# A change to a kernel

A Trainium2 kernel in raw Bass. Each change is traced through the code before it is run; then its result is given, and at the end why.

## The inputs

From the reference program:

~~~python
D_MODEL = 1024
BATCH = 1
SEQ = 512
DEPTH = 1
HGRN_KDIM = 128
HGRN_VDIM = 128
HGRN_HEADS = D_MODEL // HGRN_KDIM
HGRN_WIDTH = HGRN_HEADS * HGRN_KDIM
GLA_CHUNK = 64
SG_CHUNK = 128
SG_GROUP_CH = 128
SG_GROUPS = D_MODEL // SG_GROUP_CH
SG_WIDTH = SG_GROUPS * SG_GROUP_CH
IN_SPLITS = (HGRN_WIDTH, HGRN_WIDTH, HGRN_WIDTH, HGRN_WIDTH, HGRN_WIDTH,
             SG_WIDTH, SG_WIDTH, SG_WIDTH, D_MODEL, D_MODEL)
IN_WIDTH = 5 * HGRN_WIDTH + 3 * SG_WIDTH + 2 * D_MODEL
RMS_EPS = 1e-6
LN_EPS = 1e-5
LB_FLOOR = 1e-20
DEPTH_2 = 2
GRID_W = 64
CTX_LEN = 256
N_MIXERS = 2
BLK = 128
WINDOW = 128
ROPE_BASE = 10000.0
EPS = 1e-6
NEG_INF = -1e30
A_HEADS = 16
A_KV_HEADS = 4
A_GROUP = A_HEADS // A_KV_HEADS
A_HEAD_DIM = 64
A_WIDTH = A_HEADS * A_HEAD_DIM
A_KV_WIDTH = A_KV_HEADS * A_HEAD_DIM
A_IN = A_WIDTH + 2 * A_KV_WIDTH + A_WIDTH
B_HEADS = 16
B_NOPE = 64
B_ROPE = 32
B_V = 64
B_Q_RANK = 256
B_KV_RANK = 128
B_WIDTH = B_HEADS * B_V
_drawn_inputs = setup_inputs
def setup_inputs(seed=0):
    out = dict(first_inputs(seed))
    for name, value in second_inputs(seed + 1).items():
        if name != "x":
            out[name + "_2"] = value
    return out
def setup_inputs(seed=0):
    import zlib
    import numpy as np
    out = dict(_drawn_inputs(seed))
    spreads = {}
    factors = {'gnorm_w': 3.68,
     'ln_w': 5.623,
     'ln_b': 8.0,
     'b_s': 3.073,
     'norm_g_0_2': 8.0,
     'ada_b_0_2': 3.962,
     'a_sinks_0_2': 8.0,
     'norm_g_1_2': 8.0,
     'ada_b_1_2': 5.299,
     'b_q_norm_1_2': 8.0,
     'b_kv_norm_1_2': 8.0}
    for name, (base, spread) in spreads.items():
        noise = np.random.default_rng([zlib.crc32(name.encode()), seed]).standard_normal(out[name].shape)
        drawn = base * np.exp(spread * noise) if base else spread * noise
        out[name] = __import__('jax').numpy.asarray(drawn.astype(out[name].dtype))
    for name, factor in factors.items():
        out[name] = (out[name] * factor).astype(out[name].dtype)
    return out
~~~

## The kernel

This version passes the check below. Parts that the changes do not touch are left out, as marked.

~~~python
import concourse.bass as bass
from concourse import mybir
from contextlib import ExitStack
F32 = mybir.dt.float32
F32R = mybir.dt.float32r
U8 = mybir.dt.uint8
ACT = mybir.ActivationFunctionType
ALU = mybir.AluOpType
AX = mybir.AxisListType
P = 128
D = 1024
KT = D // P
S = 512
NT = S // P
C = 256
HEADS = 8
PAIRS = HEADS // 2
GCH = 8
STRIP = 256
RMS_EPS = 1e-6
LN_EPS = 1e-5
# ... lines 22 to 30 stand in the diff
B_QK = B_NOPE + B_ROPE
ALL = C + S
NC = C // P
BLK = 128
NEG_INF = -1e30
EPS = 1e-6
class Phase:
    def __init__(self, before, iters, strips, counted=True):
        self.iters, self.strips = iters, strips
        self.split = [i for i, s in enumerate(strips) if s != "ada"]
        self.n0 = before.n0 + before.iters * len(before.strips) if before else 0
# ... lines 42 to 46 left out
        self.last = before.strips[-2:] if before else ()
# ... lines 48 to 55 left out
    def j(self, s):
        return sum(i < s and i not in self.split for i in range(len(self.strips)))
    def a(self, it, s):
        m = len(self.strips) - len(self.split)
        return m * it + (self.a0 + sum(i < s and i not in self.split for i in range(len(self.strips))))
def block_kernel(nc, t):
    ctx = ExitStack()
    with ctx:
        place = {"at": (nc.sbuf_base + 63) // 64 * 64}
        def at(name, shape, dtype, offset):
            return nc.alloc_sbuf_tensor_at(name, shape, dtype, offset=offset)
        def region(nbytes):
            start = place["at"]
            place["at"] += (nbytes + 31) // 32 * 32
            assert place["at"] <= nc.sbuf_usable_end, place["at"] - nc.sbuf_usable_end
            return start
        KB = 1024
        r_raw, r_w = region(16 * KB), region(32 * KB)
        r_h, r_ya, r_yb = region(32 * KB), region(32 * KB), region(32 * KB)
# ... lines 75 to 102 left out
        r_s = region(20 * KB)
# ... lines 104 to 115 left out
        ident = at("ident", [P, P], F32, region(512))
# ... lines 117 to 129 left out
        sin_a = at("sin_a", [P, S], F32, r_s + 18 * KB)
        mask_a = at("mask_a", [P, C + 3 * BLK], F32, r_s + 16 * KB)
        q_sk = [at(f"q_sk{n}", [P, A_GROUP, ALL], F32R, r_h + 12 * KB * n) for n in range(2)]
        kh_sk = [at(f"kh_sk{n}", [P, ALL], F32R, r_yb + 6 * KB * n) for n in range(2)]
        kl_sk = [at(f"kl_sk{n}", [P, ALL], F32R, r_yb + 6 * KB * n + 3 * KB) for n in range(2)]
        PROB = C + 3 * BLK
        prob = [at(f"prob{n}", [P, PROB], F32, b + 4 * PROB * i) for n, (b, i) in enumerate(
            [(r_h + 24 * KB, 0), (r_h + 24 * KB, 1), (r_h + 24 * KB, 2), (r_w + 8 * KB, 0), (r_w + 8 * KB, 1),
             (r_w + 8 * KB, 2), (r_w + 24 * KB, 0), (r_w + 24 * KB, 1)])]
        pT = [at(f"pT{n}", [P, S], F32, r_tmp + 2 * KB * n) for n in range(4)]
        A_QUADS = A_KV * (NC + NT)
        m_neg = at("m_neg", [P, 4 * A_QUADS], F32, r_s + 16 * KB + 4 * PROB)
        p_sum = at("p_sum", [P, 4 * A_QUADS], F32, r_s + 16 * KB + 4 * PROB + 384)
        m_raw = at("m_raw", [P, 4 * A_QUADS], F32, r_s + 16 * KB + 4 * PROB + 768)
        r_inv = at("r_inv", [P, 4 * A_QUADS], F32, r_s + 16 * KB + 4 * PROB + 1152)
        e_sink = at("e_sink", [P, 4 * A_QUADS], F32, r_w + 31 * KB)
        r_bc = [at(f"r_bc{n}", [P, A_GROUP, A_HD], F32, r_w + 29 * KB + KB * n) for n in range(2)]
        o_gated = [at(f"o_gated{n}", [P, 2, P], F32, r_ya + 30 * KB + KB * n) for n in range(2)]
        sink_neg = at("sink_neg", [P, A_HEADS], F32, r_w + 31 * KB + 512)
        a_hi6 = at("a_hi6", [P, 6, ALL], F32R, r_yb + 12 * KB)
# ... lines 150 to 187 left out
        lb_raw = at("lb_raw", [P, 2, HEADS], F32, region(64))
        lb_exp = at("lb_exp", [P, 2, HEADS], F32, region(64))
        lb_sum = at("lb_sum", [P, 2, HEADS], F32, region(64))
        lb_soft = at("lb_soft", [P, 2, HEADS], F32, region(64))
        lb = at("lb", [P, 2, HEADS], F32, region(64))
        lb_floor = at("lb_floor", [P, 2, HEADS], F32, region(64))
        lb_rest = at("lb_rest", [P, 2, HEADS], F32, region(64))
# ... lines 195 to 201 stand in the diff
        sink8 = at("sink8", [P, A_HEADS], F32, region(64))
        mods = at("mods", [P, 2, KT], F32, region(64))
        a_small = at("a_small", [P, 2, 8], F32, region(64))
        ps = ctx.enter_context(nc.psum_tensor("ps", [P, 8, S], F32))
        def sem(name):
            return ctx.enter_context(nc.semaphore(name))
        s_raw = [sem("s_raw0"), sem("s_raw1")]
        s_hi = sem("s_hi")
# ... lines 210 to 216 stand in the diff
        s_const = sem("s_const")
        s_ones = sem("s_ones")
        s_vt = sem("s_vt")
        s_setup = sem("s_setup")
# ... lines 221 to 280 left out
        s_aqh = sem("s_aqh")
        s_aql = sem("s_aql")
# ... lines 283 to 289 stand in the diff
        s_apl = sem("s_apl")
# ... lines 291 to 296 stand in the diff
        s_arow = sem("s_arow")
        s_agh = sem("s_agh")
# ... lines 299 to 320 left out
        IN = {n: i * D for i, n in enumerate(
# ... lines 322 to 327 left out
        heads = Phase(None, PAIRS, HEAD_STRIPS)
        gates = Phase(heads, GCH // 2, GATE_STRIPS)
        merge = Phase(gates, KT // 2, MERGE_STRIPS)
# ... lines 331 to 368 left out
        def _(sp):
            sp.dma_start(x_tok[:, :, :], t["x"][0, :, :].rearrange("(n p) d -> p n d", p=P)).then_inc(s_x, 16)
            sp.dma_start(ident[:, :], t["ident"]).then_inc(s_const, 16)
# ... lines 372 to 377 left out
            def load(ph, it, s, src):
                n = ph.n(it, s)
                if s >= 2 or ph.last or not (isinstance(it, int) and it == 0):
# ... lines 381 to 383 left out
                    if kinds[0] == "ada":
                        sp.wait_ge(s_ada, ph.a(it, s) - (2 - splits) + 1)
                    else:
                        sp.wait_ge(s_lo, ph.k(it, s) - splits + 1)
                for dst, part in src:
                    sp.dma_start(dst, part).then_inc(s_raw[s % 2], 16 * (2 // len(src)))
            def heads_it(it):
                for s, kind in enumerate(HEAD_STRIPS):
# ... lines 392 to 394 left out
                    src = (ada0 if kind == "ada" else w_in)[:, :, bass.ds(c, STRIP)]
# ... lines 396 to 414 left out
            def merge_it(it):
                c, ca = it * STRIP, 2 * it * STRIP
                for s, kind in enumerate(MERGE_STRIPS):
                    if kind == "ada":
                        src = ada1[:, :, bass.ds(ca + (4 + merge.j(s)) * STRIP, STRIP)]
                    elif kind in ("ma", "mb"):
                        src = w_in[:, :, bass.ds(c + IN[kind], STRIP)]
                    else:
                        src = (wpa if kind == "pa" else wpb)[:, :, bass.ds(c, STRIP)]
# ... lines 424 to 439 left out
            sp.dma_start(sink8[:, :], t["a_sinks_0_2"].partition_broadcast(P)).then_inc(s_taba, 16)
# ... lines 441 to 450 left out
            sp.dma_start(mask_a[:, :], t["mask_a"]).then_inc(s_mska, 16)
# ... lines 452 to 455 left out
            for g in range(1, A_KV):
                for half in range(2):
                    low, up_ = slice(half * A_HD, (half + 1) * A_HD), slice((1 - half) * A_HD, (2 - half) * A_HD)
                    sp.wait_ge(s_aql, 2 * (g - 1) + half + 1)
                    dst = q_sk[g % 2][:, :, :].rearrange("p (m h) s -> p m h s", h=2)[up_, :, half, :]
                    sp.dma_start(dst.bitcast(F32), q_all[low, 2 * g:2 * g + 2, :]).then_inc(s_aqd, 16)
# ... lines 462 to 482 left out
        def _(act):
            def hi(ph, it, s, used=None):
# ... lines 485 to 490 left out
                nc.scalar.activation(w_hi[:, ph.w(s), :], raw[:, s % 2, :], ACT.Copy).then_inc(s_hi, 1)
            act.wait_ge(s_lbx, 1)
            nc.scalar.activation(lb_exp[:, :, :], lb_raw[:, :, :], ACT.Exp).then_inc(s_lbx, 1)
            for k in range(KT):
                act.wait_ge(s_xt, k + 1)
                nc.scalar.activation(xT[:, k, :], ps[:, k % 2, :], ACT.Copy).then_inc(s_xe, 1)
# ... lines 497 to 500 left out
            hi(heads, 0, 0)
            act.wait_ge(s_ms, 1)
            nc.scalar.activation(tmp[:, 3, :], tmp[:, 2, :], ACT.Sqrt).then_inc(s_rs, 1)
            for k in range(KT):
                act.wait_ge(s_h, k + 1)
                nc.scalar.activation(h_hi[:, k, :], tmp[:, k % 2, :], ACT.Copy).then_inc(s_hh, 1)
# ... lines 507 to 519 stand in the diff
                        hi(heads, it, heads.split[x + 1])
                    else:
                        hi(heads, it + 1, 0)
                    for j in range(2):
# ... lines 524 to 526 left out
                        act.wait_ge(s_proj, heads.t(it, s) + j + 1)
                        bank, a, b = ps[:, j, :], tmp[:, 2 * j, :], tmp[:, 2 * j + 1, :]
                        if kind != "i" and not (first and s == 0):
                            act.wait_ge(s_free, heads.t(it, s) + j - 1)
                        if kind == "v":
                            nc.scalar.activation(a, bank, ACT.Square).then_inc(s_sig, 1)
                            act.wait_ge(s_pre, 2 * it + j + 1)
                            nc.scalar.activation(a, b, ACT.Sigmoid).then_inc(s_sig, 1)
                        elif kind in ("ff", "fb"):
                            nc.scalar.activation(a, bank, ACT.Sigmoid)
# ... lines 537 to 542 stand in the diff
                    act.wait_ge(s_y, g + 1)
                    nc.scalar.activation(kf[:, :, :], kf_new[:, :, :], ACT.Copy)
                    nc.scalar.activation(kb[:, :, :], kb_new[:, :, :], ACT.Copy).then_inc(s_kcopy, 1)
                    act.wait_ge(s_gla, 12 * g + 1)
                    nc.scalar.activation(a_diag[:, :, :, :].rearrange("p h n s -> p (h n s)"),
                                         ps[:, 2:4, :].rearrange("p a s -> p (a s)"), ACT.Copy).then_inc(s_gcp_act, 1)
                if tt == 7:
                    act.wait_ge(s_gla, 12 * g + 9)
                    nc.scalar.activation(a_128[:, :, :, :].rearrange("p h n s -> p (h n s)"),
                                         ps[:, 2:4, :].rearrange("p a s -> p (a s)"), ACT.Copy).then_inc(s_gcp_act, 1)
                if tt == 8:
                    act.wait_ge(s_gla, 12 * g + 10)
                    nc.scalar.activation(a_256[:, :, :, :].rearrange("p h n s -> p (h n s)"),
                                         ps[:, 2:6, :].rearrange("p a s -> p (a s)"), ACT.Copy).then_inc(s_gcp_act, 1)
# ... lines 557 to 560 left out
                    act.wait_ge(s_gms, g + 1)
                    nc.scalar.activation(qb[:, :, :], kf[:, :, :], ACT.Sqrt).then_inc(s_grs, 1)
# ... lines 563 to 571 stand in the diff
            g_last = PAIRS - 1
            for g in range(GCH):
                it, s = g // 2, 2 * (g % 2)
                for j in range(2):
# ... lines 576 to 586 left out
                    if tt >= 12:
                        act.wait_ge(s_y, PAIRS + 1)
                        for k in (2 * (tt - 12), 2 * (tt - 12) + 1):
                            nc.scalar.activation(ya_hi[:, k, :], y_a[:, k, :], ACT.Copy).then_inc(s_yah, 1)
                    act.wait_ge(s_proj, gates.t(it, s) + j + 1)
                    if j == 0:
                        act.wait_ge(s_free, gates.t(it, s) - 1)
                        nc.scalar.activation(tmp[:, 0, :], ps[:, 0, :], ACT.Square).then_inc(s_sigg, 1)
                        act.wait_ge(s_preg, g + 1)
                        nc.scalar.activation(tmp[:, 0, :], tmp[:, 1, :], ACT.Sigmoid).then_inc(s_sigg, 1)
# ... lines 597 to 608 stand in the diff
                        hi(merge, it, merge.split[x + 1])
                    else:
                        hi(merge, it + 1, 0)
                    if kind in ("ma", "mb"):
                        for j in range(2):
# ... lines 614 to 619 stand in the diff
            act.wait_ge(s_proj, outs.t0)
            for k in range(KT):
                act.wait_ge(s_m, k // 2 + 1)
                nc.scalar.activation(h_hi[:, k, :], merged[:, k, :], ACT.Copy).then_inc(s_mh, 1)
            act.wait_ge(s_yal, KT)
            for k in range(KT):
                act.wait_ge(s_xt, KT + k + 1)
                nc.scalar.activation(xT[:, k, :], ps[:, 2 + k % 4, :], ACT.Copy).then_inc(s_xe, 1)
# ... lines 628 to 630 left out
            for k in range(KT):
                act.wait_ge(s_ct, k + 1)
                nc.scalar.activation(xcT[:, k, :], ps[:, 6 + k % 2, 0:C], ACT.Copy).then_inc(s_ctx, 1)
# ... lines 634 to 653 left out
            def parts(hi_of):
                for k, (dst, src) in enumerate(hi_of):
                    cnt["h"] += 1
                    act.wait_ge(s_nh, cnt["h"])
                    nc.scalar.activation(dst, src, ACT.Copy).then_inc(s_nhh, 1)
# ... lines 659 to 695 left out
            def exps(u, x, prob, src, scale, small):
                act.wait_ge(s_neg, u + 1)
                n = src.shape[-1]
                nc.scalar.activation(prob[:, x % 2, 0:n], src, ACT.Exp, bias=small[:, x % 2, 1:2], scale=scale,
                                     accum_out=small[:, x % 2, 2:3]).then_inc(s_exp, 1)
            def turned(u, x, n, pT):
# ... lines 702 to 705 left out
                nc.scalar.activation(pT[:, x % 2, 0:w], ps[:, 4, 0:w], ACT.Copy).then_inc(s_cpa, 1)
            def a_stage(g, piece):
                if piece == 0:
                    if g >= 2:
                        act.wait_ge(s_asc, 4 * (NC + NT) * (g - 1))
                    nc.scalar.activation(kh_sk[g % 2][:, :], k_all[:, g, :], ACT.Copy).then_inc(s_akh, 1)
                else:
                    half = piece - 1
                    heads_of = q_sk[g % 2][:, :, :].rearrange("p (m h) s -> p m h s", h=2)
                    r = slice(half * A_HD, (half + 1) * A_HD)
# ... lines 716 to 724 stand in the diff
                if c >= 4:
                    act.wait_ge(s_apv, c - 3)
                nc.scalar.activation(pT[c % 4][:, :], ps[:, 4, :], ACT.Copy).then_inc(s_aph, 1)
            def a_split(g):
                act.wait_ge(s_akl, A_KV)
                act.wait_ge(s_aout, (NC + NT) * (g + 1))
                for k in (2 * g, 2 * g + 1):
                    nc.scalar.activation(a_hi(k), q_all[:, k, :], ACT.Copy).then_inc(s_agh, 1)
# ... lines 733 to 735 left out
            for x in range(A_QUADS + 1):
# ... lines 737 to 742 left out
                if x < A_QUADS:
                    u = 4 * x
                    act.wait_ge(s_asum, x + 1)
                    nc.scalar.activation(e_sink[:, u:u + 4], e_sink[:, u:u + 4], ACT.Exp).then_inc(s_asink, 1)
# ... lines 747 to 752 left out
            act.wait_ge(s_atr, FIRST[A_QUADS])
# ... lines 754 to 798 left out
            for k in range(KT):
                cnt["h"] += 1
                act.wait_ge(s_nh, cnt["h"])
                nc.scalar.activation(ya_hi[:, k, :], pair(k)[:, 0:S], ACT.Copy).then_inc(s_nhh, 1)
# ... lines 803 to 806 left out
            for n in range(NT):
                for h in range(2):
                    x = 2 * n + h
                    act.wait_ge(s_ft, x + 1)
                    nc.scalar.activation(out_tok[:, n, h * S:(h + 1) * S], ps[:, 4 + x % 2, :], ACT.Copy).then_inc(s_fe, 1)
        @block.gpsimd
        def _(pool):
            def lo(ph, it, s):
# ... lines 815 to 820 stand in the diff
                pool.wait_ge(s_hh, k + 1)
                nc.gpsimd.tensor_tensor(h_lo[:, k, :], tmp[:, k % 2, :], h_hi[:, k, :].bitcast(F32),
                                        ALU.subtract).then_inc(s_hl, 1)
            for s in heads.split[1:]:
                lo(heads, 0, s)
            with pool.Fori(1, PAIRS) as it:
                for s in heads.split:
                    lo(heads, it, s)
            lo(gates, 0, 0)
            pool.wait_ge(s_lnp, 48)
            for n in range(NT):
# ... lines 832 to 834 left out
                nc.gpsimd.tensor_tensor(vs[:, n, :], vs[:, n, :], ln_b_all[:, :], ALU.add).then_inc(s_vs, 1)
# ... lines 836 to 862 left out
            def low(parts):
# ... lines 864 to 888 left out
                                        ALU.subtract).then_inc(s_akl, 1)
            def q_low(g, half):
                heads_of = q_sk[g % 2][:, :, :].rearrange("p (m h) s -> p m h s", h=2)
                r = slice(half * A_HD, (half + 1) * A_HD)
                pool.wait_ge(s_aqh, 2 * g + half + 1)
                pool.wait_ge(s_abc, (NC + NT) * (g - 1) + half + 2)
                for m in range(2):
                    q = q_all[r, 2 * g + m, :]
                    last = nc.gpsimd.tensor_tensor(q, q, heads_of[r, m, half, :].bitcast(F32), ALU.subtract)
                last.then_inc(s_aql, 1)
            def a_spread(x):
# ... lines 900 to 905 stand in the diff
                nc.gpsimd.tensor_copy(r_bc[x % 2][:, :, :], r_inv[:, 4 * x:4 * x + 4].unsqueeze(2).to_broadcast([P, A_GROUP, A_HD])).then_inc(s_abc, 1)
            def a_split(g):
# ... lines 908 to 916 stand in the diff
                        k_low(g + 1)
                    elif i <= 2:
                        q_low(g + 1, i - 1)
                elif 1 <= i <= 3:
# ... lines 921 to 945 left out
        def _(dve):
            v = nc.vector
            chain = {"n": 0}
            def link(ins):
                chain["n"] = chain["n"] + 1
                ins.then_inc(s_dve, 1)
                dve.wait_ge(s_dve, chain["n"])
# ... lines 953 to 961 left out
            link(v.tensor_tensor(lb[:, :, :], lb_soft[:, :, :], lb_soft[:, :, :], ALU.subtract))
            link(v.tensor_scalar(lb_floor[:, :, :], lb[:, :, :], LB_FLOOR, None, ALU.max))
            link(v.tensor_scalar(lb_rest[:, :, :], lb[:, :, :], -1.0, 1.0, ALU.mult, ALU.add))
            dve.wait_ge(s_sqm, KT)
            link(v.tensor_scalar(tmp[:, 3, :], ps[:, 2, :], 1.0 / D, RMS_EPS, ALU.mult, ALU.add))
            v.reciprocal(tmp[:, 2, :], tmp[:, 3, :]).then_inc(s_ms, 1)
            dve.wait_ge(s_rs, 1)
            for k in range(KT):
                if k >= 2:
                    dve.wait_ge(s_hl, k - 1)
# ... lines 972 to 979 stand in the diff
                v.tensor_tensor(qf[:, :, :], q_new[:, :, :], f_f[:, :, :], ALU.mult)
                v.tensor_tensor(qb[:, :, :], q_new[:, :, :], f_b[:, :, :], ALU.mult).then_inc(s_gprep, 1)
            def gla_double(g, l):
# ... lines 983 to 987 left out
                else:
                    src = tot_a if l % 2 == 0 else tot_b
# ... lines 990 to 1008 left out
            def gla_keep(g, l):
                bank = 2 + 2 * (l % 2)
                v.copy_predicated(a_diag[:, :, :, :].rearrange("p h n s -> p (h n) s"),
                                  masks[:, l - 1, :].unsqueeze(1).to_broadcast([P, 2 * NT, P]),
                                  ps[:, bank:bank + 2, :].rearrange("p a (n s) -> p (a n) s", s=P)).then_inc(s_gcp_dve, 1)
            def gla_norm(g):
                dve.wait_ge(s_gla, 12 * g + 12)
                v.tensor_scalar(kb[:, :, :], ps[:, 4:6, :], 1.0 / P, RMS_EPS, ALU.mult, ALU.add).then_inc(s_gcp_dve, 1)
# ... lines 1017 to 1022 left out
                v.tensor_tensor(y_a[:, bass.ds(2 * g, 2), :], kb[:, :, :], g_a[:, :, :], ALU.mult).then_inc(s_y, 1)
                dve.wait_ge(s_y, g + 2)
            def head_tiles(it, first):
                g = it - 1
                sig = 12 * it
                for x, s in enumerate(heads.split):
                    kind = HEAD_STRIPS[s]
                    for j in range(2):
# ... lines 1031 to 1043 left out
                        bank, a, b = ps[:, j, :], tmp[:, 2 * j, :], tmp[:, 2 * j + 1, :]
# ... lines 1045 to 1049 left out
                        elif kind == "ga":
                            sig += 1
                            dve.wait_ge(s_sig, sig)
                            v.tensor_tensor(g_a[:, j, :], bank, a, ALU.mult).then_inc(s_free, 1)
                        elif kind == "v":
                            sig += 1
                            dve.wait_ge(s_sig, sig)
                            v.tensor_scalar(b, a, GELU_B, GELU_A, ALU.mult, ALU.add).then_inc(s_dve, 1)
                            link_at(it, 2 * j + 1)
                            v.tensor_tensor(b, b, bank, ALU.mult).then_inc(s_pre, 1)
                            sig += 1
                            dve.wait_ge(s_sig, sig)
                            v.tensor_tensor(vs[:, 2 * j:2 * j + 2, bass.ds(it * STRIP, STRIP)],
                                            bank.rearrange("p (n c) -> p n c", c=STRIP),
                                            a.rearrange("p (n c) -> p n c", c=STRIP), ALU.mult).then_inc(s_free, 1)
                        elif kind == "i":
                            dve.wait_ge(s_proj, heads.t(it, s) + j + 1)
                            v.tensor_copy(v_tok[:, 2 * j:2 * j + 2, :],
                                          bank.rearrange("p (n c) -> p n c", c=STRIP)).then_inc(s_free, 1)
# ... lines 1069 to 1075 left out
                    if kind == "fb":
                        dve.wait_ge(s_free, heads.t(it, s) + 2)
                        v.tensor_tensor(k_sum[:, :, :], kf_new[:, :, :], kb_new[:, :, :], ALU.add).then_inc(s_ks, 1)
# ... lines 1079 to 1138 left out
            def merge_dve(it):
                for x, s in enumerate(merge.split):
                    for j in range(2):
                        col = bass.ds(2 * it + j, 1)
                        if x in (0, 2):
                            dve.wait_ge(s_sigm, 4 * it + x + j + 1)
                            dve.wait_ge(s_free, merge.t(it, s) + j)
                            dve.sem_inc(s_free, 1)
                        elif x == 1:
                            dve.wait_ge(s_proj, merge.t(it, s) + j + 1)
                            v.tensor_tensor(merged[:, col, :], ps[:, j, :], tmp[:, j, :], ALU.mult).then_inc(s_free, 1)
                        else:
                            dve.wait_ge(s_proj, merge.t(it, s) + j + 1)
                            v.tensor_tensor(tmp[:, 2 + j, :], ps[:, j, :], tmp[:, 2 + j, :], ALU.mult).then_inc(s_dve, 1)
                            dve.wait_ge(s_dve, 2 * it + base_m + j + 1)
                            v.tensor_tensor(merged[:, col, :], merged[:, col, :], tmp[:, 2 + j, :], ALU.add).then_inc(s_free, 1)
                dve.wait_ge(s_free, merge.t(it, 4) + 2)
# ... lines 1156 to 1159 left out
            def residual(tiles):
                for k in tiles:
                    dve.wait_ge(s_xe, KT + k + 1)
                    dve.wait_ge(s_proj, outs.t0 + k + 1)
                    v.tensor_tensor(xT[:, k, :], xT[:, k, :], ps[:, k % 2, :], ALU.add).then_inc(s_free, 1)
# ... lines 1165 to 1189 left out
            dve.wait_ge(s_adaev, 24)
            ada_a = modulation(0, "norm_g_0_2")
            done = {"h": 0}
            def modulate(x, n, a, o, root, rootw):
                for k in range(KT):
# ... lines 1195 to 1197 left out
                    v.tensor_scalar(tmp[:, k % 2, 0:n], tmp[:, k % 2, 0:n], mods[:, o, k:k + 1], a[:, 0, k, o:o + 1],
                                    ALU.mult, ALU.add).then_inc(s_nh, 1)
# ... lines 1200 to 1234 left out
            for j in range(2):
                dve.wait_ge(s_proj, a_kv.t(0, 1) + j + 1)
                dst = va[:, NC:NC + NT, :] if j == 0 else va[:, 0:NC, :]
                src = ps[:, 2 * j:2 * j + (2, 1)[j], :].rearrange("p a s -> p (a s)").rearrange("p (n c) -> p n c", c=STRIP)
                v.tensor_copy(dst, src).then_inc(s_free, 1)
# ... lines 1240 to 1247 left out
            def a_max(x, h):
                g, i = QUADS[x]
                n = P * len(BLOCKS[x])
                u = 4 * x + h
                dve.wait_ge(s_asc, u + 1)
# ... lines 1253 to 1277 stand in the diff
                    dve.wait_ge(s_apv, c - 3)
# ... lines 1279 to 1287 stand in the diff
                dve.wait_ge(s_apv, FIRST[x + 1])
                gate = g_ctx[:, 2 * g:2 * g + 2, i * P:(i + 1) * P] if i < NC else g_lat[:, 2 * g:2 * g + 2, (i - NC) * P:(i - NC + 1) * P]
                dve.wait_ge(s_arow, x + 1)
                bank = ps[:, 6 + x % 2, :].rearrange("p (a m q) -> p a m q", a=2, m=2)
                link(v.tensor_tensor(o_gated[x % 2][:, :, :], bank[:, 0], gate, ALU.mult))
                v.tensor_tensor(q_all[:, 2 * g:2 * g + 2, i * P:(i + 1) * P], bank[:, 1], o_gated[x % 2][:, :, :],
# ... lines 1294 to 1309 left out
            def weighed(u, x, dst):
                dve.wait_ge(s_pv, u + 1)
                v.tensor_scalar(dst, ps[:, 6, 0:A_HD], a_small[:, x % 2, 6:7], None, ALU.mult).then_inc(s_oo, 1)
# ... lines 1313 to 1316 left out
            for half in range(2):
                low, up_ = slice(half * A_HD, (half + 1) * A_HD), slice((1 - half) * A_HD, (2 - half) * A_HD)
                dve.wait_ge(s_aqh, half + 1)
# ... lines 1320 to 1343 left out
            for k in range(KT):
# ... lines 1345 to 1347 left out
                v.scalar_tensor_tensor(xcT[:, k, :], ps[:, 2 * j + 1, 0:C], ada_a[:, 2, k, 1:2], xcT[:, k, :],
                                       ALU.mult, ALU.add).then_inc(s_free, 1)
# ... lines 1350 to 1409 left out
            for x in range(len(units) + 2):
                u = x
                if x < len(units):
                    dve.wait_ge(s_sc, u + 1)
                    src = ps[:, 2 * (x % 2):2 * (x % 2) + 2, :].rearrange("p a s -> p (a s)")[:, 0:ALL]
# ... lines 1415 to 1431 left out
            for k in range(KT):
                dve.wait_ge(s_proj, b_out.t0 + k + 1)
                v.scalar_tensor_tensor(x1T[:, k, :], ps[:, k % 2, :], ada_b[:, 2, k, 0:1], x1T[:, k, :],
                                       ALU.mult, ALU.add).then_inc(s_free, 1)
# ... lines 1436 to 1440 left out
        def _(pe):
# ... lines 1442 to 1445 left out
            nc.tensor.transpose(ps[:, 3, 0:VROWS], vec_rows[0:VROWS, :], ident[0:VROWS, 0:VROWS]).then_inc(s_vt, 1)
# ... lines 1447 to 1461 left out
            def project(ph, it, s, j, tok, xh=h_hi, xl=h_lo, ready=None):
# ... lines 1463 to 1475 left out
                else:
                    c = slice(j * P, (j + 1) * P)
                    for k in range(KT):
                        if ready:
                            pe.wait_ge(ready[0], ready[1] + k + 1)
                        mm(ps[:, j, :], wh[:, k, c], xh[:, k, :], start=(k == 0), stop=False)
# ... lines 1482 to 1501 stand in the diff
                    pe.wait_ge(s_y, g + 1)
# ... lines 1503 to 1506 left out
                elif step <= 7:
# ... lines 1508 to 1540 left out
                elif step == 10:
                    pe.wait_ge(s_gcp_act, 3 * g + 3)
                    for h in range(2):
                        for n in range(NT):
# ... lines 1545 to 1548 left out
                            for i, (m, a) in enumerate(att):
# ... lines 1550 to 1554 left out
                last.then_inc(s_gla, 1)
            def head_tiles(it, first):
# ... lines 1557 to 1564 stand in the diff
                        project(heads, it, s, j, kind in ("v", "i"), ready=(s_hl, 0) if first and tt == 0 else None)
                        if not first:
                            if tt == 0:
# ... lines 1568 to 1573 stand in the diff
            def mix(g):
                if g == 0:
                    pe.wait_ge(s_vs, NT)
                    pe.wait_ge(s_wst, 2)
                    pe.wait_ge(s_adaev, gates.a0)
# ... lines 1579 to 1583 left out
            for g in range(GCH):
                it, s = g // 2, 2 * (g % 2)
                for j in range(2):
# ... lines 1587 to 1589 left out
                    if tt <= 10:
                        gla(PAIRS - 1, tt + 1)
# ... lines 1592 to 1599 stand in the diff
                for s, kind in enumerate(MERGE_STRIPS):
                    if kind == "ada":
# ... lines 1602 to 1607 stand in the diff
            for k in range(KT):
                if k >= 4:
                    pe.wait_ge(s_xe, KT + k - 3)
                for n in range(NT):
                    last = nc.tensor.transpose(ps[:, 2 + k % 4, n * P:(n + 1) * P], x_again[:, n, k * P:(k + 1) * P], ident[:, :])
# ... lines 1613 to 1615 left out
            def norm(src_tiles, n, banks=(2,)):
                for k in range(src_tiles):
                    cnt["sq"] += 1
                    pe.wait_ge(s_nsq, cnt["sq"])
                    for b, w in zip(banks, n):
                        src = (tmp[:, k % 2, :] if len(banks) == 1 else
# ... lines 1622 to 1630 left out
            pe.wait_ge(s_adaev, 24)
# ... lines 1632 to 1888 left out
def tables():
# ... lines 1890 to 1896 left out
    def rotary(dim, heads, ahead=0):
# ... lines 1898 to 1907 left out
    mask_a = np.zeros((P, C + 3 * BLK), np.float32)
# ... lines 1909 to 1928 left out
~~~

## The check

Each version is built for the chip and then run in the instruction-level simulator with its race detector on. The run must end, and the outputs must be finite and agree with the reference within bounds. A version can fail by a data race, a semaphore race, a deadlock, NaN or inf, wrong values, a read of memory that it has not written, or a refusal by the build. The simulator fills memory that was never written with NaN and refuses most reads of bytes that still belong to an earlier tile. The race detector takes semaphore waits and drains, with what follows from them, as order. Queue order serves between TensorE's matmuls and transposes, except in the row-tile case below; on another engine it does not order a compute instruction's write after an earlier compute instruction's read, whatever the distance. It also counts as data races, when nothing orders them, two engines on one PSUM bank and 32-partition quadrant, reads included; two matmuls from different row tiles of one tiling mode into one bank and quadrant; and two Pool instructions in which different Q7 cores both read or both write the same 16 partitions, the cores being counted from each operand's start partition. A wait on an engine's compute instruction covers its earlier compute instructions. Most reads of SBUF or PSUM bytes last written under another tensor's name are refused, padding included.

## Change 1, to the kernel above

~~~diff
--- before.py
+++ after.py
@@ -22,9 +22,9 @@
 LB_FLOOR = 1e-20
 GELU_A = 2.0 * 0.7978845608028654
 GELU_B = GELU_A * 0.044715
-HEAD_STRIPS = ("q", "v", "ff", "ada", "fb", "i", "ga", "ada")
+HEAD_STRIPS = ("q", "v", "ff", "ada", "fb", "i", "ada", "ga")
 GATE_STRIPS = ("u|gb", "ada", "u|gb", "ada")
-MERGE_STRIPS = ("ma", "pa", "ada", "mb", "pb", "ada")
+MERGE_STRIPS = ("ma", "pa", "ada", "mb", "ada", "pb")
 OUT_STRIPS = ("o", "o")
 A_HEADS, A_KV, A_HD, A_GROUP = 16, 4, 64, 4
 B_HEADS, B_NOPE, B_ROPE, B_V, B_QR, B_KVR = 16, 64, 32, 64, 256, 128
@@ -195,7 +195,11 @@
         ada = at("ada", [P, 96], F32, region(384))
         c_sig = at("c_sig", [P, 2, KT], F32, region(64))
         c_raw = cols("c_2").tensor[:, ROW["c_2"][0]:ROW["c_2"][0] + 16].rearrange("p (o k) -> p o k", o=2)
-        cT = at("cT", [P, KT, 2], F32, region(64))
+        cT = at("cT", [P, 2 * KT + 32], F32, region(192))
+        ada_sb = [at(f"ada_sb{n}", [P, STRIP], F32, b) for n, b in enumerate((r_s + 10 * KB, r_yb + 4 * KB, r_s + 16 * KB))]
+        def ada_mid(ph, it, s):
+            return ada_sb[0 if ph is heads else 1 if ph is gates and it == 0 else 2]
+        pick2 = at("pick2", [P, 2], F32, region(32))
         v_stat = at("v_stat", [P, NT, 2], F32, r_mv)
         v_rstd = at("v_rstd", [P, NT], F32, r_mv + 32)
         v_bn = at("v_bn", [P, 2, 6], F32, r_mv + 64)
@@ -210,7 +214,10 @@
         s_lo = sem("s_lo")
         s_proj = sem("s_proj")
         s_ada = sem("s_ada")
+        s_adasb = sem("s_adasb")
+        s_adasum = sem("s_adasum")
         s_adaev = sem("s_adaev")
+        s_czero = sem("s_czero")
         s_free = sem("s_free")
         s_sig = sem("s_sig")
         s_pre = sem("s_pre")
@@ -283,7 +290,6 @@
         s_aqd = sem("s_aqd")
         s_asc = sem("s_asc")
         s_amax = sem("s_amax")
-        s_aneg = sem("s_aneg")
         s_aexp = sem("s_aexp")
         s_atr = sem("s_atr")
         s_aph = sem("s_aph")
@@ -291,6 +297,7 @@
         s_apv = sem("s_apv")
         s_aout = sem("s_aout")
         s_asink = sem("s_asink")
+        s_asums = sem("s_asums")
         s_ainv = sem("s_ainv")
         s_asum = sem("s_asum")
         s_abc = sem("s_abc")
@@ -507,13 +514,18 @@
             act.wait_ge(s_wst, 1)
             nc.scalar.activation(wsT[:, :, :].rearrange("p g s -> p (g s)"), ps[:, 4:6, :].rearrange("p a s -> p (a s)"), ACT.Copy).then_inc(s_wst, 1)
             nc.scalar.activation(c_sig[:, :, :], c_raw, ACT.Sigmoid).then_inc(s_setup, 1)
+            def ada_part(ph, it, s, bank):
+                act.wait_ge(s_ada, ph.a(it, s) + 1)
+                nc.scalar.activation(ada_mid(ph, it, s)[:, :], ps[:, bank, 0:STRIP], ACT.Copy).then_inc(s_adasb, 1)
+            def ada_out(ph, it, s, bank):
+                act.wait_ge(s_adasum, ph.a(it, s) + 1)
+                nc.scalar.activation(ada[:, bass.ds(4 * ph.a(it, s), 4)], ps[:, bank, STRIP:STRIP + 4],
+                                     ACT.Copy).then_inc(s_adaev, 1)
             def head_tiles(it, first):
                 sig = 13 * it
                 for s, kind in enumerate(HEAD_STRIPS):
                     if kind == "ada":
-                        act.wait_ge(s_ada, heads.a(it, s) + 1)
-                        nc.scalar.activation(ada[:, bass.ds(4 * heads.a(it, s), 4)],
-                                             ps[:, 6 + heads.j(s), 0:4], ACT.Copy).then_inc(s_adaev, 1)
+                        ada_part(heads, it, s, 6 + heads.j(s))
                         continue
                     x = heads.split.index(s)
                     if x + 1 < NSPLIT_H:
@@ -537,6 +549,8 @@
                             nc.scalar.activation(b, bank, ACT.Sigmoid, scale=-1.0).then_inc(s_sig, 1)
                         elif kind in ("q", "ga"):
                             nc.scalar.activation(a, bank, ACT.Sigmoid).then_inc(s_sig, 1)
+                        if j == 0 and s in (4, 7):
+                            ada_out(heads, it, s - 1, 6 + heads.j(s - 1))
             def gla_act(g, tt):
                 if tt == 0:
                     act.wait_ge(s_ks, g + 1)
@@ -563,9 +577,6 @@
             head_tiles(0, True)
             with act.Fori(1, PAIRS) as it:
                 head_tiles(it, False)
-            def ada_out(ph, it, s, bank):
-                act.wait_ge(s_ada, ph.a(it, s) + 1)
-                nc.scalar.activation(ada[:, bass.ds(4 * ph.a(it, s), 4)], ps[:, bank, 0:4], ACT.Copy).then_inc(s_adaev, 1)
             def split_y(g):
                 act.wait_ge(s_yb, g + 1)
                 nc.scalar.activation(yb_hi[:, g, :], tmp[:, 3, :], ACT.Copy).then_inc(s_ybh, 1)
@@ -597,12 +608,15 @@
                     else:
                         act.wait_ge(s_free, gates.t(it, s))
                         nc.scalar.activation(tmp[:, 2, :], ps[:, 1, :], ACT.Sigmoid).then_inc(s_sigg, 1)
-                ada_out(gates, it, s + 1, 6)
+                    if j == 0 and g:
+                        ada_out(gates, (g - 1) // 2, 2 * ((g - 1) % 2) + 1, 6)
+                ada_part(gates, it, s + 1, 6)
             split_y(GCH - 1)
+            ada_out(gates, gates.iters - 1, 3, 6)
             def merge_act(it):
                 for s, kind in enumerate(MERGE_STRIPS):
                     if kind == "ada":
-                        ada_out(merge, it, s, 7 - merge.j(s))
+                        ada_part(merge, it, s, 7 - merge.j(s))
                         continue
                     x = merge.split.index(s)
                     if x < 3:
@@ -614,6 +628,10 @@
                             act.wait_ge(s_proj, merge.t(it, s) + j + 1)
                             act.wait_ge(s_free, merge.t(it, s) + j - 1)
                             nc.scalar.activation(tmp[:, x + j, :], ps[:, j, :], ACT.Sigmoid).then_inc(s_sigm, 1)
+                            if j == 1 and s == 3:
+                                ada_out(merge, it, 2, 7)
+                    elif s == 5:
+                        ada_out(merge, it, 4, 6)
             act.wait_ge(s_ybl, GCH)
             with act.Fori(0, merge.iters) as it:
                 merge_act(it)
@@ -716,9 +734,9 @@
                     nc.scalar.activation(heads_of[r, :, half, :], q_all[r, 2 * g:2 * g + 2, :], ACT.Copy).then_inc(s_aqh, 1)
             def a_exp(x, h):
                 u, n = 4 * x + h, P * len(BLOCKS[x])
-                act.wait_ge(s_aneg, 2 * x + h // 2 + 1)
+                act.wait_ge(s_amax, u + 1)
                 p = prob[u % 8][:, 0:n]
-                nc.scalar.activation(p, p, ACT.Exp, bias=m_neg[:, u:u + 1], scale=float(A_HD) ** -0.5,
+                nc.scalar.activation(p, p, ACT.Exp, bias=m_neg[:, u:u + 1], scale=-1.0,
                                      accum_out=p_sum[:, u:u + 1]).then_inc(s_aexp, 1)
             def a_even(c):
                 act.wait_ge(s_atr, c + 1)
@@ -815,6 +833,7 @@
                 pool.wait_ge(s_hi, ph.k(it, s) + 1)
                 nc.gpsimd.tensor_tensor(w_lo[:, ph.w(s), :], raw[:, s % 2, :], w_hi[:, ph.w(s), :].bitcast(F32),
                                         ALU.subtract).then_inc(s_lo, 1)
+            nc.gpsimd.memset(cT[:, :], 0.0).then_inc(s_czero, 1)
             nc.gpsimd.memset(ones[:, :], 1.0).then_inc(s_ones, 1)
             lo(heads, 0, 0)
             for k in range(KT):
@@ -900,6 +919,10 @@
                 g, i = divmod(x, NC + NT)
                 if i == 3 and g + 1 < A_KV:
                     pool.wait_ge(s_aql, 2 * (g + 1))
+                u = 4 * x
+                pool.wait_ge(s_aexp, u + 4)
+                pool.wait_ge(s_asink, x + 1)
+                nc.gpsimd.tensor_tensor(r_inv[:, u:u + 4], p_sum[:, u:u + 4], e_sink[:, u:u + 4], ALU.add).then_inc(s_asums, 1)
                 pool.wait_ge(s_ainv, x + 1)
                 if x >= 2:
                     pool.wait_ge(s_arow, x - 1)
@@ -908,9 +931,17 @@
                 for k in (2 * g, 2 * g + 1):
                     pool.wait_ge(s_agh, k + 1)
                     nc.gpsimd.tensor_tensor(a_lo[:, k, :], q_all[:, k, :], a_hi(k).bitcast(F32), ALU.subtract).then_inc(s_agl, 1)
+            def a_sinks(x):
+                u, g = 4 * x, x // (NC + NT)
+                pool.wait_ge(s_amax, u + 4)
+                nc.gpsimd.tensor_tensor(e_sink[:, u:u + 4], m_neg[:, u:u + 4], sink8[:, A_GROUP * g:A_GROUP * (g + 1)],
+                                        ALU.add).then_inc(s_asum, 1)
             k_low(0)
+            a_sinks(0)
             for x in range(A_QUADS):
                 a_spread(x)
+                if x + 1 < A_QUADS:
+                    a_sinks(x + 1)
                 g, i = divmod(x, NC + NT)
                 if g + 1 < A_KV:
                     if i == 0:
@@ -972,8 +1003,11 @@
                 v.scalar_tensor_tensor(tmp[:, k % 2, :], xT[:, k, :], cols("norm_w")[:, k:k + 1], tmp[:, 3, :],
                                        ALU.mult, ALU.mult).then_inc(s_h, 1)
             dve.wait_ge(s_setup, 1)
-            v.tensor_tensor(cT[:, :, :].rearrange("p k o -> p o k"), c_raw, c_sig[:, :, :],
+            dve.wait_ge(s_czero, 1)
+            v.tensor_tensor(cT[:, 0:2 * KT].rearrange("p (k o) -> p o k", o=2), c_raw, c_sig[:, :, :],
                             ALU.mult).then_inc(s_setup, 1)
+            pairs = ident[:, :].rearrange("p (q r) -> p r q", r=32)[:, 0:2, :]
+            v.tensor_reduce(pick2[:, :], pairs, AX.X, ALU.add).then_inc(s_setup, 1)
             def flat(x):
                 return x[:, :, :].rearrange("p h s -> p (h s)")
             def gla_init(g):
@@ -1253,25 +1287,16 @@
                 if x >= 2 and h == 0:
                     dve.wait_ge(s_atr, FIRST[x - 1])
                 src = ps[:, 2 * (u % 2):2 * (u % 2) + 2, :].rearrange("p a s -> p (a s)")[:, 0:n]
-                out, peak = prob[u % 8][:, 0:n], m_raw[:, u:u + 1]
+                out, low, sink = prob[u % 8][:, 0:n], m_neg[:, u:u + 1], sink_neg[:, A_GROUP * g + h:A_GROUP * g + h + 1]
                 if i == NC:
                     mk = bass.AP(tensor=mask_a[:, :].tensor, offset=mask_a[:, :].offset,
                                  ap=[mask_a[:, :].ap[0], [C + BLK, 2], [1, C]])
                     v.tensor_tensor_reduce(out=out.rearrange("p (a b) -> p a b", a=2), in0=src.rearrange("p (a b) -> p a b", a=2),
-                                           in1=mk, scale=1.0, scalar=NEG_INF, op0=ALU.add, op1=ALU.max,
-                                           accum_out=peak).then_inc(s_amax, 1)
+                                           in1=mk, scale=-float(A_HD) ** -0.5, scalar=sink, op0=ALU.add, op1=ALU.min,
+                                           accum_out=low).then_inc(s_amax, 1)
                 else:
-                    v.tensor_tensor_reduce(out=out, in0=src, in1=mask_a[:, 0:n], scale=1.0, scalar=NEG_INF,
-                                           op0=ALU.add, op1=ALU.max, accum_out=peak).then_inc(s_amax, 1)
-                if h % 2:
-                    dve.wait_ge(s_amax, u + 1)
-                    v.scalar_tensor_tensor(m_neg[:, u - 1:u + 1], m_raw[:, u - 1:u + 1], -float(A_HD) ** -0.5,
-                                           sink_neg[:, A_GROUP * g + h - 1:A_GROUP * g + h + 1], ALU.mult,
-                                           ALU.min).then_inc(s_aneg, 1)
-                if h == 3:
-                    dve.wait_ge(s_aneg, 2 * x + 2)
-                    v.tensor_tensor(e_sink[:, u - 3:u + 1], m_neg[:, u - 3:u + 1], sink8[:, A_GROUP * g:A_GROUP * (g + 1)],
-                                    ALU.add).then_inc(s_asum, 1)
+                    v.tensor_tensor_reduce(out=out, in0=src, in1=mask_a[:, 0:n], scale=-float(A_HD) ** -0.5, scalar=sink,
+                                           op0=ALU.add, op1=ALU.min, accum_out=low).then_inc(s_amax, 1)
             def a_odd(c):
                 dve.wait_ge(s_atr, c + 1)
                 if c >= 4:
@@ -1279,9 +1304,7 @@
                 v.tensor_copy(pT[c % 4][:, :], ps[:, 5, :]).then_inc(s_apl, 1)
             def a_inverse(x):
                 u = 4 * x
-                dve.wait_ge(s_aexp, u + 4)
-                dve.wait_ge(s_asink, x + 1)
-                link(v.tensor_tensor(r_inv[:, u:u + 4], p_sum[:, u:u + 4], e_sink[:, u:u + 4], ALU.add))
+                dve.wait_ge(s_asums, x + 1)
                 v.reciprocal(r_inv[:, u:u + 4], r_inv[:, u:u + 4]).then_inc(s_ainv, 1)
             def a_done(x):
                 g, i = QUADS[x]
@@ -1482,20 +1505,22 @@
                         mm(ps[:, j, :], wh[:, k, c], xl[:, k, :], start=False, stop=False)
                         last = mm(ps[:, j, :], wl[:, k, c], xh[:, k, :], start=False, stop=(k == KT - 1))
                 last.then_inc(s_proj, 1)
-            def ada_strip(ph, it, s, bank=None):
+            def ada_strip(ph, it, s, bank):
                 a = ph.a(it, s)
                 pe.wait_ge(s_raw[s % 2], 16 * ph.n(it, s) + 32 - 16 * (s % 2))
-                if bank == 6:
+                if not (isinstance(a, int) and a < 1):
                     pe.wait_ge(s_adaev, a)
-                elif not (isinstance(a, int) and a < 2):
-                    pe.wait_ge(s_adaev, a - 1)
-                bank = 6 + ph.j(s) if bank is None else bank
                 w = k_of(raw, s % 2)
+                for k in range(KT):
+                    q = k % 4 * 32
+                    last = mm(ps[q:q + 32, bank, 0:STRIP], cT[:, 2 * k:2 * k + 32], w[:, k, :], start=(k < 4), stop=(k >= 4))
+                last.then_inc(s_ada, 1)
+            def ada_sum(ph, it, s, bank):
+                pe.wait_ge(s_adasb, ph.a(it, s) + 1)
                 for m in range(2):
-                    for k in range(KT):
-                        last = mm(ps[:, bank, 2 * m:2 * m + 2], w[:, k, m * P:(m + 1) * P], cT[:, k, :],
-                                  start=(k == 0), stop=(k == KT - 1))
-                last.then_inc(s_ada, 1)
+                    last = mm(ps[:, bank, STRIP + 2 * m:STRIP + 2 * m + 2], ada_mid(ph, it, s)[:, m * P:(m + 1) * P], pick2[:, :],
+                              start=True, stop=True)
+                last.then_inc(s_adasum, 1)
             def gla(g, step):
                 if step == 0:
                     pe.wait_ge(s_ks, g + 1)
@@ -1557,8 +1582,8 @@
                 for s, kind in enumerate(HEAD_STRIPS):
                     if kind == "ada":
                         if first and s == 3:
-                            pe.wait_ge(s_setup, 2)
-                        ada_strip(heads, it, s)
+                            pe.wait_ge(s_setup, 3)
+                        ada_strip(heads, it, s, 6 + heads.j(s))
                         continue
                     for j in range(2):
                         tt = 2 * heads.split.index(s) + j
@@ -1568,6 +1593,8 @@
                                 gla(it - 1, 0)
                             if tt <= 10:
                                 gla(it - 1, tt + 1)
+                        if j == 0 and s in (4, 7):
+                            ada_sum(heads, it, s - 1, 6 + heads.j(s - 1))
             head_tiles(0, True)
             with pe.Fori(1, PAIRS) as it:
                 head_tiles(it, False)
@@ -1592,8 +1619,10 @@
                     project(gates, it, s, j, False)
                     if j == 0 and g:
                         mix(g - 1)
+                        ada_sum(gates, (g - 1) // 2, 2 * ((g - 1) % 2) + 1, 6)
                 ada_strip(gates, it, s + 1, 6)
             mix(GCH - 1)
+            ada_sum(gates, gates.iters - 1, 3, 6)
             pe.wait_ge(s_yal, KT)
             pe.wait_ge(s_ybl, GCH)
             with pe.Fori(0, merge.iters) as it:
@@ -1602,6 +1631,8 @@
                         ada_strip(merge, it, s, 7 - merge.j(s))
                         continue
                     for j in range(2):
+                        if j == 1 and s in (3, 5):
+                            ada_sum(merge, it, s - 1, 7 - merge.j(s - 1))
                         x_hi, x_lo = {"pa": (ya_hi, ya_lo), "pb": (yb_hi, yb_lo)}.get(kind, (h_hi, h_lo))
                         project(merge, it, s, j, False, x_hi, x_lo)
             pe.wait_ge(s_x2, 16)
~~~

### Trace

1. Hunks in order.
- The last "ada" strip moves: heads s=3 and s=6 (was 7), merge s=2 and s=4 (was 5).
- `cT` becomes flat [P, 48]. New `ada_sb[0..2]` at `r_s + 10 KB`, `r_yb + 4 KB`, `r_s + 16 KB`, 1 KiB each. New `pick2`.
- New semaphores `s_adasb`, `s_adasum`, `s_czero`, `s_asums`; `s_aneg` goes.
- ACT: `ada_part` copies PSUM columns 0:256 to `ada_mid`; `ada_out` copies columns 256:260 to `ada`; new call sites in heads, gates, merge.
- ACT `a_exp` waits on `s_amax`, scale -1.
- Pool: memset of `cT`; the `r_inv` add and the `e_sink` add move from DVE to Pool.
- DVE: writes `cT[:, 0:16]`, builds `pick2`; `a_max` reduces with min straight into `m_neg`.
- PE: `ada_strip` writes four 32-partition column tiles; `ada_sum` folds them; the `s_setup` wait goes to 3.

2. Ada arithmetic. For k=0..7, q = 0,32,64,96,0,32,64,96. The stationary `cT[:, 2k:2k+32]` ends at column 46 of 48, all written by the memset. Output rows q and q+1 hold tile k for o=0,1; `start=(k < 4)` opens each quadrant once and k+4 accumulates. The Trainium skill, "PSUM — Partial Sum Buffer", states that groups in different quadrants of a bank are independent and that column tiles may share a bank. `pick2[p, r]` sums `ident[p, 32q + r]`, so it is 1 at p = 32q + r and 0 on the junk rows, which are finite. `ada_sum` therefore adds the four quadrants. Its second `start=True` clears bits, not data, and nothing accumulates later. The values agree.

3. `cT` and `pick2` ordering. DVE waits `s_czero` 1 before its write. `s_setup`: ACT gives 1, the DVE `cT` write 2, the reduce 3; PE waits 3. The last two increments come from one engine. `ident` is read by DVE after `s_sqm`, which follows PE work on `xT`, itself made by transposes with `ident`. Closed.

4. Strip parity. `raw` slot is `s % 2`. Heads ada s=6 now uses slot 0, "ga" s=7 slot 1. `load` chooses `s_ada` or `s_lo` from `kinds`; lines 381 to 383 are left out, and `Phase.last` follows the tuples. The printed formula `ph.a(it, s) - (2 - splits) + 1`: for load s=5 after ada s=3, the two strips before are ada and fb, splits=1, a(0,5)=1, wait 1: correct. For next trip s=0, the strips before are ada and ga, splits=1, a(1,0)=2, wait 2: correct. `s_ada` still rises after the matmuls that read `raw`.

5. Heads, bank use. a = 2·it (bank 6, s=3), 2·it+1 (bank 7, s=6). `ada_strip(a)` waits `s_adaev >= a`, so every earlier `ada_out` has finished, and with it `ada_sum(a-1)`, the reader of `ada_mid`. `ada_part(a)` waits `s_ada` a+1, `ada_sum` waits `s_adasb` a+1, `ada_out` waits `s_adasum` a+1. Each bank passes PE, ACT, PE, ACT in a chain. In the `Fori` body a is not an int and the wait is taken; trip 1 waits 2, met by `ada_out` at s=7 of trip 0. Is there a cycle? PE: project(4,0), `ada_sum`; ACT: `ada_part` after s=2, then `hi`, sigmoids j=0, `ada_out`. The weights for s=4 were split during s=2, before `ada_part`. No cycle.

6. Gates. a0 = 8. g=0: `ada_strip` a=8 waits `s_adaev` 8, given at the end of heads. g=1, j=0: PE runs project, `mix(0)`, `ada_sum(8)`; ACT runs Square, Sigmoid, then `ada_out(8)`. Both ada strips of trip 0 use `ada_sb[1]`; a=9 is summed at g=2 with it=(2-1)//2=0, the same buffer as its `ada_part`. g=7 gives a=15, summed after `mix(7)`; ACT calls `split_y(7)` then `ada_out(15)`; `ada_sum` needs only `s_adasb` 16, given before `split_y`. The bank that `mix` writes is left out.

7. Merge, cycle search. a0 = 16; s=2 bank 7, s=4 bank 6; total 24 matches `s_adaev, 24`. PE: project(3,0), `ada_sum(2)`, project(3,1), `ada_strip(4)` waiting `s_adaev` a, project(5,0), `ada_sum(4)`, project(5,1). ACT at s=3: `hi` for s=5, sigmoids j=0,1, `ada_out(2)`; then `ada_part(4)`; at s=5 `hi(merge, it + 1, 0)`, `ada_out(4)`. `hi` for s=5 needs raw slot 1, free once mb is split, and the "pa" weights consumed, earlier on PE. `hi(it+1, 0)` needs raw slot 0, loaded after `s_ada` for s=4, which follows `ada_out(2)`; ACT has passed that. `ada_sum(4)` needs `ada_part(4)` and project(5,0), neither behind `ada_out(4)`. The loop drains.

8. Aliased `ada_sb`. `ada_sb[2]` occupies bytes 16384 to 17408 of `r_s`, the first KiB of `mask_a`. Its last reader is `ada_sum(23)`; PE and DVE both wait `s_adaev` 24 afterwards, and the mask is loaded in layer two, behind waits that are left out. The first-layer tenants of `r_s + 10 KB`, `r_yb + 4 KB` and `r_s + 16 KB` are in lines 75 to 115 and 150 to 187, left out. What shows: `r_yb` takes `yb_hi` through `split_y`, and the switch of buffer after gates trip 0 fits tile 2 being written only later. No printed line shows an overlap with live data.

9. Attention values. Old: m_neg = min(-c·max(s+mask), sink_neg), p = exp(c·(s+mask) + m_neg). New: out = -c·(s+mask), accumulated by min from `sink`, giving the same m_neg; exp(-out + m_neg) is the same p. Masked entries give +1.25e29, then exp of a large negative, 0. This rests on `scale` multiplying the op0 result and `scalar` seeding the reduction, as the old seed `NEG_INF` indicates; the Trainium skill does not say whether a pointer seed is accepted there. `sink_neg` is written on DVE before, as the removed op read it there; the writer is left out.

10. Attention ordering. `a_exp` waits `s_amax` u+1, covering `prob` and `m_neg[u]`. `a_sinks(x)` waits `s_amax` 4x+4; ACT's exp on `e_sink` waits `s_asum` x+1; the Pool add waits `s_aexp` u+4 and `s_asink` x+1; DVE waits `s_asums` x+1; the Pool copy waits `s_ainv`. All columns are unique per quad, so no overwrite of a read. All operands are SBUF, legal on Pool, and start at partition 0. The neighbours `q_low` at partition 64 touch `q_all` and `q_sk`, other bytes. `sink8` reaches Pool through `s_amax`, after DVE built `sink_neg` from it.

11. Cycle on Pool? Order: spread(x), sinks(x+1), `k_low`/`q_low`. sinks(x+1) needs all four maxes of quad x+1, which need scores of x+1 and `s_atr` FIRST[x]. Scores of group g+1 need the low parts, issued at i=0..2, before sinks at i=5. If DVE issues `a_inverse(x)` after `a_max(x+1)`, those maxes do not depend on spread(x); if before, the exps of x do not depend on spread(x) either. The driving loops are left out; no printed wait closes a cycle.

12. Weighing. No certain fault follows from the printed lines. The open risks, in rank: an unordered overlap of an `ada_sb` buffer with an unseen tenant, then a build refusal of the pointer seed or column tiles. The riskiest visible access is `ada_part` rewriting `ada_mid` after PE read it, closed by `pe.wait_ge(s_adaev, a)` followed by `act.wait_ge(s_ada, ph.a(it, s) + 1)`. The forecast is a pass.

Verdict before the run: it passes the check (chance of passing: 60 in 100).

### Result

The version failed with a data race.

~~~text
RaceCondition: Serialization hazard (Pool instruction with Q7 core 4 reading SBUF partitions 64-79 then Pool instruction with Q7 core 0 reading SBUF partitions 64-79): the earlier instruction is Pool instruction #140 and engine Pool is only synchronized with Pool instructions through #139 when the current instruction issues; two Q7 cores both reading, or both writing, the same 16 SBUF partitions at the same time can corrupt data and hang the Pool engine (seen on trn2 hardware). Make the Pool engine wait for the earlier instruction's completion before it issues the current one.
Earlier instruction:
I-2540 :  PL TensorTensor wait:S[s_amax]>=16 out=[dt.float32@e_sink_123_set+12:[[96, 128], [1, 4]]] in=[dt.float32@m_neg_119_set+12:[[96, 128], [1, 4]], dt.float32@sink8_171_set:[[16, 128], [1, 4]]] op=AluOpType.add  update:S[s_asum]++1
Current instruction:
I-2543 :  PL TensorTensor wait:S[s_abc]>=3 out=[dt.float32@q_all_91_set+394752:[[6144, 64], [1, 768]]] in=[dt.float32@q_all_91_set+394752:[[6144, 64], [1, 768]], dt.float32@q_sk1_102_set+197376:[[3072, 64], [1, 768]]] op=AluOpType.subtract 
~~~

## Trying a fix

The earlier instruction, Pool #140, waits `s_amax` 16 and updates `s_asum`: it is the add of `a_sinks(3)`, since 4 * 3 + 4 = 16. It covers 128 partitions, so core 4 reads 64-79. The current one waits `s_abc` 3 and subtracts: `q_low(1, 1)`. Its slice starts at partition 64, so core 0 reads 64-79. At x = 2 Pool issues `a_spread(2)`, `a_sinks(3)`, `q_low(1, 1)`. The third `s_abc` increment is the copy of `a_spread(2)`, #139, so the wait stops one short. The new line `a_sinks(x + 1)` set this off. A repair can make `q_low` wait for that add. There x = (NC + NT) * (g - 1) + half + 1, and `a_sinks(x + 1)` brings `s_asum` to x + 2. Moving the call behind `q_low` would need a wait in the other direction. This one line serves every group.

~~~diff
--- before.py
+++ after.py
@@ -912,4 +912,5 @@
                 pool.wait_ge(s_aqh, 2 * g + half + 1)
                 pool.wait_ge(s_abc, (NC + NT) * (g - 1) + half + 2)
+                pool.wait_ge(s_asum, (NC + NT) * (g - 1) + half + 3)
                 for m in range(2):
                     q = q_all[r, 2 * g + m, :]
~~~

For `q_low(1, 1)` the new wait is `s_asum` 4, the increment of `a_sinks(3)`; groups 2 and 3 give 10 and 16, again the add just issued. The way back is closed: `a_spread` at i = 3 waits `s_aql` before its new add. The awaited add already stands ahead of `q_low` in Pool's queue, so no dependence on another engine is added. What remains is a fault later in attention or the second layer that this stop hid. Chance of passing: 86 in 100.

The patched version passed the check.

The run confirms that the added `s_asum` wait removes the reported hazard and that no second fault hid behind it; the patched version was not run on a chip. The patch cures the fault and keeps the whole change. It gives up the overlap of `a_sinks` with the half-0 `q_low`, where both start at partition 0 and need no wait. The `s_abc` wait beside it is now redundant. No other printed place needs mending.

## Why change 1 failed

The check's rule decides the case: two unordered Pool instructions may not have different Q7 cores both read, or both write, the same 16 partitions, whatever the bytes. In the passing kernel the wait in `q_low` reached the last Pool instruction ahead of it, the `r_bc` copy. The Trainium skill, "GPSIMD Engine Reference", agrees that consecutive Pool instructions are no barrier between cores. This kernel was not run on a chip.

The trace in hindsight. Step 10 went wrong: "The neighbours `q_low` at partition 64 touch `q_all` and `q_sk`, other bytes." It found the right neighbour and assumed that disjoint bytes suffice. The check's rule counts partitions and cores, not bytes.

Step 11 wrote out the Pool order with `a_sinks(x + 1)` ahead of `q_low`, but searched it only for cycles. Holding the waits in `q_low` against that order would have shown that the `s_abc` wait stops one instruction short of the new add. Whether the `s_aqh` wait reaches it through ACT rests on the ACT loop, which is left out; the message shows that it does not.

Step 12's forecast of a pass was wrong, and its open risks leave out this hazard. The two open risks it ranked, `ada_sb` overlap and a build refusal, stopped neither this build nor the patched version's run. Its "riskiest visible access", the rewrite of `ada_mid`, was the wrong one: the `s_abc` wait that stops short in `q_low` was also visible.

To carry over. When a change inserts a Pool instruction, compare the start partitions of its operands with those of every Pool instruction that is not ordered with it, neighbours first. Where different cores would both read, or both write, the same 16 partitions, check that the later instruction is ordered after the earlier, even if the bytes are disjoint. A wait on the increment of the earlier, or of a Pool compute instruction after it, gives that order; so does a wait on another engine's work that itself waited for one of these.
